# A change to a kernel

A Trainium2 kernel in raw Bass. Each change is traced through the code before it is run; then its result is given, and at the end why.

## The inputs

From the reference program:

~~~python
D_MODEL = 1024
BATCH = 1
SEQ = 256
DEPTH = 2
HEAD_DIM = 64
N_MIX_HEADS = 12
SWA_KV_HEADS = 3
SWA_WINDOW = 128
DIL_GROUPS = ((128, 1), (512, 4), (2048, 16))
DIL_HEADS = 4
MAX_DIL = 16
N_MEM = 256
MEM_HEADS = 4
BLOCK = 128
N_BUCKETS = 32
MAX_DISTANCE = 2048
D_FF = 3584
N_EXPERTS = 8
TOP_K = 2
EPS = 1e-5
NEG = -1e30
SWA_IN = N_MIX_HEADS * HEAD_DIM + 2 * SWA_KV_HEADS * HEAD_DIM + MEM_HEADS * HEAD_DIM
DIL_IN = len(DIL_GROUPS) * 3 * DIL_HEADS * HEAD_DIM + MEM_HEADS * HEAD_DIM
SWA_CAT = N_MIX_HEADS * HEAD_DIM + MEM_HEADS * HEAD_DIM
DIL_CAT = DIL_HEADS * HEAD_DIM + MEM_HEADS * HEAD_DIM
kernel_name = "hybrid_swa_sink_dilated_moe_trunk"
_drawn_inputs = setup_inputs
def setup_inputs(seed: int = 0) -> dict:
    key = jax.random.key(seed)
    ks = iter(jax.random.split(key, 32))
    f32 = jnp.float32
    n_even, n_odd = (DEPTH + 1) // 2, DEPTH // 2
    def nrm(shape, scale):
        return jax.random.normal(next(ks), shape, f32) * scale
    def gain(shape):
        return 1.0 + nrm(shape, 0.02)
    d = D_MODEL
    return {
        "x": nrm((BATCH, SEQ, d), 1.0),
        "mem": nrm((BATCH, N_MEM, d), 1.0),
        "rel_bias_table": nrm((N_BUCKETS, N_MIX_HEADS), 0.2),
        "mem_norm": gain((d,)),
        "norm_mix": gain((DEPTH, d)),
        "norm_ffn": gain((DEPTH, d)),
        "final_norm": gain((d,)),
        "swa_w_in": nrm((n_even, d, SWA_IN), d ** -0.5),
        "swa_sinks": nrm((n_even, N_MIX_HEADS), 0.5),
        "swa_w_mem_kv": nrm((n_even, d, 2 * MEM_HEADS * HEAD_DIM), d ** -0.5),
        "swa_w_out": nrm((n_even, SWA_CAT, d), SWA_CAT ** -0.5),
        "dil_w_in": nrm((n_odd, d, DIL_IN), d ** -0.5),
        "dil_w_mem_kv": nrm((n_odd, d, 2 * MEM_HEADS * HEAD_DIM), d ** -0.5),
        "dil_w_out": nrm((n_odd, DIL_CAT, d), DIL_CAT ** -0.5),
        "ffn_gate": nrm((n_even, d, D_FF), d ** -0.5),
        "ffn_up": nrm((n_even, d, D_FF), d ** -0.5),
        "ffn_down": nrm((n_even, D_FF, d), D_FF ** -0.5),
        "router": nrm((n_odd, d, N_EXPERTS), d ** -0.5),
        "moe_gate": nrm((n_odd, N_EXPERTS, d, D_FF), d ** -0.5),
        "moe_up": nrm((n_odd, N_EXPERTS, d, D_FF), d ** -0.5),
        "moe_down": nrm((n_odd, N_EXPERTS, D_FF, d), D_FF ** -0.5),
    }
def setup_inputs(seed=0):
    import zlib
    import numpy as np
    out = dict(_drawn_inputs(seed))
    spreads = {}
    factors = {'mem_norm': 6.672,
     'norm_mix': 5.164,
     'final_norm': 7.513,
     'swa_sinks': 6.37,
     'norm_ffn': 3.579}
    for name, (base, spread) in spreads.items():
        noise = np.random.default_rng([zlib.crc32(name.encode()), seed]).standard_normal(out[name].shape)
        drawn = base * np.exp(spread * noise) if base else spread * noise
        out[name] = __import__('jax').numpy.asarray(drawn.astype(out[name].dtype))
    for name, factor in factors.items():
        out[name] = (out[name] * factor).astype(out[name].dtype)
    return out
~~~

## The kernel

This version passes the check below. Parts that the changes do not touch are left out, as marked.

~~~python
from contextlib import ExitStack
import numpy as np
import concourse.bass as bass
from concourse import mybir
F32 = mybir.dt.float32
F32R = mybir.dt.float32r
I32 = mybir.dt.int32
ACT = mybir.ActivationFunctionType
ALU = mybir.AluOpType
AX = mybir.AxisListType
P = 128
D = 1024
SEQ = 256
TILES = SEQ // P
KT = D // P
DFF = 3584
FCH = 512
STEPS = DFF // FCH
FT = FCH // P
NE = 8
HD = 64
NH = 12
MH = 4
ITEMS = NH + MH
# ... lines 25 to 27 left out
RAW = 6
CUT = 3
UNIT = 2048
SWA_IN = 1408
DIL_IN = 2560
MAX_OVER = (2 * SEQ) // (P + 1)
JOBS = NE + MAX_OVER
COLS = JOBS + 1
RLEN = 3 * P
CHUNKS = (
    [("mk0", 512, 8, 0), ("mk1", 512, 8, 0)]
    + [("si", min(512, SWA_IN - o), 8, o) for o in range(0, SWA_IN, 512)]
    + [("so", 512, 8, o) for o in range(0, D, 512)]
    + [("di", 512, 8, o) for o in range(0, DIL_IN, 512)]
    + [("do", 512, 4, o) for o in range(0, D, 512)]
# ... lines 43 to 45 left out
    first, n, ffn = [], 0, None
    for name, _, rows, _ in CHUNKS:
# ... lines 48 to 52 left out
FIRST, FFN0, MOE0 = plan_units()
C_SI, C_SO, C_DI, C_DO = 2, 5, 7, 12
ACT_EV = [sum(CHUNKS[i][0] not in ("so", "do") for i in range(c + 1)) for c in range(len(CHUNKS))]
DVE_EV = [sum(2 if CHUNKS[i][0] in ("so", "do") else 1 for i in range(c + 1)) for c in range(len(CHUNKS))]
TR_BANKS = [4, 4, 4, 4, 4, 2, 4]
TR0 = [sum(TR_BANKS[:i]) for i in range(len(TR_BANKS) + 1)]
T_MEM, T_MIX0, T_CAT0, T_FFN0, T_MIX1, T_CAT1, T_ROUTE = range(7)
XT_FREE = [0, FIRST[C_SI], FIRST[C_SO], FFN0, FIRST[C_DI], FIRST[C_DO]]
# ... lines 61 to 86 left out
def wait(eng, sem, value):
    if not isinstance(value, int) or value > 0:
        eng.wait_ge(sem, value)
def free(ap, *dims):
    return bass.AP(ap.tensor, ap.offset, [list(ap.ap[0])] + [list(d) for d in dims])
def trunk(nc, x, mem, rel_bias_table, mem_norm, norm_mix, norm_ffn, final_norm, swa_w_in, swa_sinks,
# ... lines 93 to 102 left out
    gains = [mem_norm, norm_mix[0, :], norm_ffn[0, :], norm_mix[1, :], norm_ffn[1, :], final_norm]
    bias_rows = [nc.dram_tensor(f"bias_rows_{i}", (NH, RLEN), F32, kind="Internal").ap() for i in range(2)]
    ctx = ExitStack()
    with ctx:
        def sb(name, shape, dt=F32, scope=ctx):
            return scope.enter_context(nc.sbuf_tensor(name, shape, dt))
        def sem(name):
            return ctx.enter_context(nc.semaphore(name))
        raw = sb("raw", [P, RAW, UNIT])
        whi = sb("whi", [P, CUT, UNIT], F32R)
        wlo = sb("wlo", [P, CUT, UNIT], F32R)
        h = sb("h", [P, TILES, D])
        hn = sb("hn", [P, TILES, D])
        xhi = sb("xhi", [P, KT, SEQ], F32R)
        xlo = sb("xlo", [P, KT, SEQ], F32R)
        gain = sb("gain", [P, 2, D])
        memkv = sb("memkv", [P, 2, TILES, 512])
# ... lines 120 to 122 left out
        ident, anti, before, ones, iota = (mats[:, i * P:(i + 1) * P] for i in range(5))
        tri, eps, expert_no = mats[:, 640:704], mats[:, 704:705], mats[:, 705:713]
        ssq, std, rstd = stats[:, 0:12], stats[:, 16:28], stats[:, 32:44]
        with ExitStack() as mix:
            proj = sb("proj", [P, TILES, DIL_IN], scope=mix)
            bias = sb("bias", [P, NH, SEQ], scope=mix)
            qk = sb("qk", [HD, 2, 512], scope=mix)
            probs = sb("probs", [P, 2, 512], scope=mix)
            probsT = sb("probsT", [P, 2, 512], scope=mix)
            oraw = sb("oraw", [P, TILES, ITEMS, HD], scope=mix)
            sm = sb("sm", [P, 512], scope=mix)
        with ExitStack() as glu:
# ... lines 135 to 148 left out
            rt = sb("rt", [P, 1024], scope=glu)
            rw = sb("rw", [P, KT, NE], scope=glu)
            pos = sb("pos", [P, TILES, COLS], scope=glu)
# ... lines 152 to 157 stand in the diff
        xtf = memkv[:, :, :, :].rearrange("p l t c -> p (l t c)").rearrange("p (k t) -> p k t", k=KT)
        ps = ctx.enter_context(nc.psum_tensor("ps", [P, 8, 512], F32))
# ... lines 160 to 166 stand in the diff
            sem("table_one"), sem("rows_mm"), sem("rows_sb"), sem("rows_out"), sem("bias_in"))
        sq_done, std_done, rstd_done, hn_done = sem("sq_done"), sem("std_done"), sem("rstd_done"), sem("hn_done")
        tr_done, xhi_ready, xlo_ready = sem("tr_done"), sem("xhi_ready"), sem("xlo_ready")
        chunk_done, ev_act, ev_dve, y0_done = sem("chunk_done"), sem("ev_act"), sem("ev_dve"), sem("y0_done")
        qkT_done, qk_ready, s_done, nmr_done, nm_ready = (
            sem("qkT_done"), sem("qk_ready"), sem("s_done"), sem("nmr_done"), sem("nm_ready"))
        p_ready, pT_done, pT_ready, o_done, o_out = (
            sem("p_ready"), sem("pT_done"), sem("pT_ready"), sem("o_done"), sem("o_out"))
        fexp_in, fexp_out, cat_done = sem("fexp_in"), sem("fexp_out"), sem("cat_done")
        dve_chain = sem("dve_chain")
# ... lines 177 to 183 left out
        pick_ready, gx_done, put_done, gxhi, gxlo, put_out, put_now = (
            sem("pick_ready"), sem("gx_done"), sem("put_done"), sem("gxhi"), sem("gxlo"), sem("put_out"),
            sem("put_now"))
        yhi_ready, ylo_ready, sc_done, h_added = sem("yhi_ready"), sem("ylo_ready"), sem("sc_done"), sem("h_added")
# ... lines 188 to 199 left out
        B_U, B_G, B_Y = (0, 1), (2, 3), ((4, 5), (6, 7))
        B_X, B_PUT, B_SC = (6, 7), 3, (1, 3, 6, 7)
# ... lines 202 to 217 left out
        def _(sp):
            for t in range(TILES):
                sp.dma_start(hn[:, t, :], mem[0, t * P:(t + 1) * P, :]).then_inc(mem_in[t], 16)
            def load(c, rounds, src):
                wait(sp, lo_ready, c + RAW * rounds - RAW + 1)
                dst = raw[:, c % RAW, 0:span(c)].rearrange("p (k f) -> p k f", k=src.shape[-2])
                sp.dma_start(dst, src).then_inc(raw_full[c % RAW], 16)
            def load_chunks(lo, hi):
                for k in range(lo, hi):
                    name, width, rows_, off = CHUNKS[k]
                    for i in range(rows_ // 4):
# ... lines 229 to 234 stand in the diff
            with sp.Fori(1, STEPS) as s:
                for i in range(4):
                    load(FFN0 - 2 + i, s, ffn_in[i // 2][:, i % 2 * 4:i % 2 * 4 + 4, bass.ds(s * FCH, FCH)])
# ... lines 238 to 263 left out
            for t in range(TILES):
                sp.wait_ge(hn_done, 2 * 5 + t + 1)
                sp.dma_start(out[0, t * P:(t + 1) * P, :], hn[:, t, :]).then_inc(out_done, 16)
            sp.wait_ge(out_done, 16 * TILES)
        @block.gpsimd
        def _(pool):
            def load_gain(k):
                if k >= 2:
                    pool.wait_ge(hn_done, 2 * (k - 2) + 2)
# ... lines 273 to 280 stand in the diff
            pool.dma_start(bias_rows[0], rows[0:NH, 0, :]).then_inc(rows_out, 16)
            for g in range(3):
                pool.dma_start(bias_rows[1][4 * g:4 * g + 4, :], rows[0:4, 1 + g, :]).then_inc(rows_out, 16)
            pool.wait_ge(rows_out, 64)
# ... lines 285 to 299 left out
        def _(act):
# ... lines 301 to 307 left out
            def cut_upto(n):
                while nxt[0] < n:
                    cut(nxt[0], 0)
                    nxt[0] += 1
# ... lines 312 to 315 left out
            def norm_root(k, t, src):
                wait(act, sq_done, 2 * k + t)
                act.activation(squares[:, :], src[:, t, :], ACT.Square,
                               accum_out=ssq[:, 2 * k + t:2 * k + t + 1]).then_inc(sq_done, 1)
                act.wait_ge(sq_done, 2 * k + t + 1)
# ... lines 321 to 327 stand in the diff
            def chunk_out(c, dst):
                cut_upto(FIRST[c] + CHUNKS[c][2] // 4 + 2)
                act.wait_ge(chunk_done, c + 1)
                act.activation(dst, ps[:, 4 + 2 * (c % 2), 0:CHUNKS[c][1]], ACT.Copy).then_inc(ev_act, 1)
            def attention(layer):
                base = ITEMS * layer
                for n in range(ITEMS + 1):
                    if n < ITEMS:
                        act.wait_ge(qkT_done, base + n + 1)
                        wait(act, s_done, base + n - 1)
                        act.activation(qk[:, n % 2, :], ps[0:HD, 0, :], ACT.Copy).then_inc(qk_ready, 1)
# ... lines 339 to 369 left out
            for t in range(TILES):
                xT_hi(T_MEM, t)
                cut_upto(t + 1)
            act.wait_ge(x_in, 16)
# ... lines 374 to 390 stand in the diff
            preload(ACT.Sqrt)
            cut_upto(FFN0 + 1)
            for t in range(TILES):
                act.wait_ge(ev_dve, DVE_EV[C_SO + 1] - 1 + t)
# ... lines 395 to 422 left out
            for c in range(C_DI, C_DO):
                chunk_out(c, proj[:, 0, CHUNKS[c][3]:CHUNKS[c][3] + CHUNKS[c][1]])
            attention(1)
# ... lines 426 to 435 stand in the diff
                    act.activation(part(xtf, half, t), four(b), ACT.Copy).then_inc(xtf_ready, 1)
            for t in range(TILES):
                act.wait_ge(hn_done, 9 + t)
                act.activation(nhi[:, t, :], hn[:, t, :], ACT.Copy).then_inc(nhi_ready, 1)
            preload(ACT.Exp)
            cut_upto(MOE0 + 3)
# ... lines 442 to 451 stand in the diff
            def y_hi(prev):
                act.wait_ge(units_done, prev * FFN_UNITS + FFN_UNITS + MOE0)
# ... lines 454 to 466 stand in the diff
                    y_hi(prev)
                    for i in range(2, 6):
                        cut(MOE0 + i, r)
                glu_silu(0, r + EV_MOE, units_done, r * 6 + MOE0 + 4)
                if not first:
                    act.wait_ge(sc_done, 4 * prev + 4)
                act.wait_ge(put_out, 2 * job + 2)
                act.activation(put[:, :], put_next[:, :], ACT.Copy).then_inc(put_now, 1)
                act.activation(gate[:, :], gate_next[:, :], ACT.Copy).then_inc(put_now, 1)
                glu_thi(0, r + EV_MOE, r * 6 + MOE0 + 4)
                with act.Fori(1, STEPS) as s:
                    rs = s + job * STEPS
                    for i in range(4):
                        cut(MOE0 + i, rs)
                    glu_silu(0, rs + EV_MOE, units_done, rs * 6 + MOE0 + 2)
# ... lines 482 to 498 stand in the diff
            nxt = [0]
            chain = [0]
            def link(ins):
                chain[0] += 1
                ins.then_inc(dve_chain, 1)
                dve.wait_ge(dve_chain, chain[0])
            def cut(c, rounds):
                dve.wait_ge(hi_ready, c + RAW * rounds + 1)
                n = span(c)
                dve.tensor_tensor(wlo[:, c % CUT, 0:n], raw[:, c % RAW, 0:n], whi[:, c % CUT, 0:n].bitcast(F32),
                                  ALU.subtract).then_inc(lo_ready, 1)
            def cut_upto(n):
                while nxt[0] < n:
                    cut(nxt[0], 0)
                    nxt[0] += 1
            def norm(k, t, src):
# ... lines 515 to 521 stand in the diff
                for b, half in token_banks(op, t):
                    dve.wait_ge(xhi_ready, TR0[op] + b + 1)
                    dve.tensor_tensor(part(xlo, half, t), four(b), part(xhi, half, t).bitcast(F32), ALU.subtract)\
                        .then_inc(xlo_ready, 1)
            def chunk_out(c, dst):
                cut_upto(FIRST[c] + CHUNKS[c][2] // 4 + 2)
                dve.wait_ge(units_done, FIRST[c] + CHUNKS[c][2] // 4)
                dve.tensor_copy(dst, ps[:, 5 + 2 * (c % 2), 0:CHUNKS[c][1]]).then_inc(ev_dve, 1)
            def chunk_add(c, t):
                cols = slice(CHUNKS[c][3], CHUNKS[c][3] + 512)
                if t == 0:
                    dve.wait_ge(chunk_done, c + 1)
                else:
                    dve.wait_ge(units_done, FIRST[c] + CHUNKS[c][2] // 4)
                dve.tensor_tensor(h[:, t, cols], h[:, t, cols], ps[:, 4 + 2 * (c % 2) + t, :], ALU.add)\
                    .then_inc(ev_dve, 1)
            nm = sm[:, 32:64].rearrange("p (q i) -> p q i", q=2)
            den = sm[:, 64:96].rearrange("p (q i) -> p q i", q=2)
            wts = sm[:, 96:128].rearrange("p (q i) -> p q i", q=2)
            def attention(layer, factors, weights):
                base = ITEMS * layer
                for n in range(1, ITEMS + 2):
                    i = n - 1
                    if i < ITEMS:
# ... lines 546 to 562 left out
                        dve.tensor_scalar(free(sm[:, 32 + i:33 + i], (16, 2)), free(sm[:, i:i + 1], (16, 2)), -0.125,
                                          None, ALU.mult).then_inc(nm_ready, 1)
                    i = n - 2
                    if 0 <= i < ITEMS:
                        dve.wait_ge(pT_done, base + i + 1)
                        wait(dve, o_done, base + i - 1)
                        w = 384 if i < NH else 512
                        dve.tensor_copy(probsT[:, i % 2, 0:w], ps[:, 1 + (base + i) % 2, 0:w]).then_inc(pT_ready, 1)
                    if n in (6, 10, 14):
                        g = (n - 6) // 4
                        dve.wait_ge(o_done, 4 * (4 * layer + g + 1))
                        dve.tensor_copy(oraw[:, :, 4 * g:4 * g + 4, :].rearrange("p q i d -> p q (i d)"),
# ... lines 575 to 583 stand in the diff
                    .then_inc(cat_done, 1)
            def factors0():
                f = sm[:, 128:152].rearrange("p (q i) -> p q i", q=2)
# ... lines 587 to 594 left out
            def weights0():
                f = sm[:, 128:152].rearrange("p (q i) -> p q i", q=2)
                es = sm[:, 152:176].rearrange("p (q i) -> p q i", q=2)
                tmp = sm[:, 200:224].rearrange("p (q i) -> p q i", q=2)
                dve.wait_ge(fexp_out, 1)
# ... lines 600 to 610 stand in the diff
                link(dve.tensor_tensor(low, nm[:, :, 0:4], nm[:, :, 4:8], ALU.min))
                link(dve.tensor_tensor(low, low, nm[:, :, 8:12], ALU.min))
                for g in range(3):
                    last = dve.tensor_tensor(f[:, :, g, :], low, nm[:, :, 4 * g:4 * g + 4], ALU.subtract)
                last.then_inc(fexp_in, 1)
            def weights1():
                f = sm[:, 128:152].rearrange("p (q g i) -> p q g i", q=2, g=3)
                tmp = sm[:, 200:224].rearrange("p (q g i) -> p q g i", q=2, g=3)
                tot = sm[:, 184:192].rearrange("p (q i) -> p q i", q=2)
                dve.wait_ge(fexp_out, 2)
                link(dve.tensor_tensor(sm[:, 200:224].rearrange("p (q i) -> p q i", q=2),
                                       sm[:, 128:152].rearrange("p (q i) -> p q i", q=2), den[:, :, 0:NH], ALU.mult))
                link(dve.tensor_tensor(tot, tmp[:, :, 0, :], tmp[:, :, 1, :], ALU.add))
# ... lines 624 to 638 stand in the diff
            def glu_tlo(t, ev):
                dve.wait_ge(thi_ready, ev + 1)
                dve.tensor_tensor(tlo[:, :, t * P:(t + 1) * P], ps[:, B_G[t], :].rearrange("p (k t) -> p k t", k=FT),
# ... lines 642 to 645 left out
            for t in range(TILES):
                xT_lo(T_MEM, t)
                cut_upto(t + 1)
# ... lines 649 to 663 stand in the diff
            for t in range(TILES):
                chunk_add(C_SO, t)
# ... lines 666 to 691 left out
            def ffn_add(t):
# ... lines 693 to 696 left out
                for b in range(2):
                    dve.tensor_tensor(h[:, t, b * 512:(b + 1) * 512], h[:, t, b * 512:(b + 1) * 512],
                                      ps[:, B_Y[t][b], :], ALU.add).then_inc(ffn_added, 1)
# ... lines 700 to 705 left out
            xT_lo(T_MIX1, 1)
            for c in range(C_DI, C_DO):
# ... lines 708 to 722 stand in the diff
            dve.memset(zero[:, :].bitcast(F32), 0.0).then_inc(zero_set, 1)
            dve.memset(pos[:, :, :], -1.0)
# ... lines 725 to 733 left out
            top, tot = rt[:, 352:354], rt[:, 354:356]
# ... lines 735 to 766 left out
            def table_of_jobs():
# ... lines 768 to 779 left out
                for t in range(TILES):
# ... lines 781 to 784 left out
                    link(dve.tensor_tensor(pr, oh3, free(comb[:, t, 0:1], (0, MAX_OVER), (1, NE)), ALU.mult))
                    link(dve.tensor_reduce(comb[:, t, NE:JOBS], pr, AX.X, ALU.add))
# ... lines 787 to 793 stand in the diff
                for t in range(TILES):
                    dve.tensor_scalar(pick[:, t, :], iota, pos[:, t, bass.ds(q, 1)], None, ALU.is_equal)\
                        .then_inc(pick_ready, 1)
            def gather_lo(q):
                for b in range(2):
                    dve.wait_ge(gxhi, 2 * q + b + 1)
                    dve.tensor_tensor(xlo[:, 4 * b:4 * b + 4, 0:P], four(B_X[b]),
                                      xhi[:, 4 * b:4 * b + 4, 0:P].bitcast(F32), ALU.subtract).then_inc(gxlo, 1)
            def y_lo(prev):
                for b in range(2):
                    dve.wait_ge(yhi_ready, 2 * prev + 1 + b)
                    dve.scalar_tensor_tensor(ylo[:, b * 512:(b + 1) * 512], ps[:, B_Y[0][b], :], gate[:, 0:1],
                                             yhi[:, b * 512:(b + 1) * 512].bitcast(F32), ALU.mult, ALU.subtract)\
                        .then_inc(ylo_ready, 1)
            def add_scattered(prev):
                for n in range(4):
                    dve.wait_ge(sc_done, 4 * prev + 1 + n)
# ... lines 811 to 831 stand in the diff
                    add_scattered(prev)
                glu_tlo(0, r + EV_MOE)
                with dve.Fori(1, STEPS) as s:
                    rs = s + job * STEPS
                    for i in range(4):
                        cut(MOE0 + i, rs)
                    glu_mul(0, rs + EV_MOE)
# ... lines 839 to 855 stand in the diff
        def _(pe):
            def three(dst, ahi, alo, bhi, blo, start, stop):
                pe.matmul(dst, ahi, bhi, start=start, stop=False)
                pe.matmul(dst, ahi, blo, start=False, stop=False)
                return pe.matmul(dst, alo, bhi, start=False, stop=stop)
            def transpose_x(op, t):
                turned = op in (T_CAT0, T_CAT1)
                for b, half in token_banks(op, t):
                    for j in range(4):
                        kt = 4 * half + j
                        dst, src = ps[:, b, j * P:(j + 1) * P], hn[:, t, kt * P:(kt + 1) * P]
# ... lines 867 to 871 left out
            def norm_transposed(k, op, t):
                pe.wait_ge(hn_done, 2 * k + t + 1)
                transpose_x(op, t)
            def chunk(c, op=None, between=None):
                _, width, rows_, _ = CHUNKS[c]
                if c >= 2:
                    pe.wait_ge(ev_act, ACT_EV[c - 2])
                    pe.wait_ge(ev_dve, DVE_EV[c - 2])
                n_units = rows_ // 4
                if op is None:
                    order = [(i, t) for i in range(n_units) for t in range(TILES)]
                else:
                    order = [(i, t) for t in range(TILES) for i in range(n_units)]
                for step, (i, t) in enumerate(order):
                    u = FIRST[c] + i
                    pe.wait_ge(lo_ready, u + 1)
                    if op is not None:
                        pe.wait_ge(xlo_ready, TR0[op] + t * n_units + i + 1)
                    dst = ps[:, 4 + 2 * (c % 2) + t, 0:width]
                    for j in range(4):
                        kt = 4 * i + j
                        cols = slice(j * width, (j + 1) * width)
                        last = three(dst, xhi[:, kt, t * P:(t + 1) * P], xlo[:, kt, t * P:(t + 1) * P],
                                     whi[:, u % CUT, cols], wlo[:, u % CUT, cols], kt == 0, kt == 4 * n_units - 1)
                    if t == TILES - 1:
                        last.then_inc(units_done, 1)
                    elif i == n_units - 1:
                        last.then_inc(chunk_done, 1)
                    if step == 0 and between is not None:
                        between()
            def attention(layer):
                base = ITEMS * layer
                for n in range(ITEMS + 3):
# ... lines 905 to 914 left out
                    if 0 <= i < ITEMS:
# ... lines 916 to 919 left out
                        for qb in range(TILES):
                            nk = w0 if qb == 0 else SEQ
                            dst = ps[:, bank, qb * w0:qb * w0 + nk]
# ... lines 923 to 948 left out
            def in_tile(c, rounds, t, bank, half):
                for j in range(4):
                    kt = 4 * half + j
                    cols = slice(j * FCH, (j + 1) * FCH)
# ... lines 953 to 955 left out
            def unit_in(c, rounds, tiles, bank, half, first_tile_done=None):
                pe.wait_ge(lo_ready, c + RAW * rounds + 1)
                for t in range(tiles):
                    last = in_tile(c, rounds, t, bank, half)
                    if first_tile_done is not None and t == 0:
                        last.then_inc(first_tile_done, 1)
                last.then_inc(units_done, 1)
            def out_tile(c, t, half, final):
                for j in range(2):
                    ft = 2 * half + j
                    for b in range(2):
                        cols = slice(j * D + b * 512, j * D + b * 512 + 512)
# ... lines 968 to 981 left out
            def products_in(c, rounds, tiles, ev=None):
                for i in range(2):
                    unit_in(c + i, rounds, tiles, B_U, i)
                if ev is not None:
                    pe.wait_ge(tlo_ready, ev)
                unit_in(c + 2, rounds, tiles, B_G, 0)
                unit_in(c + 3, rounds, tiles, B_G, 1, g_done if tiles > 1 else None)
# ... lines 989 to 991 left out
                        pe.matmul(ps[:, B_Y[t][b], :], zero[:, 0:P], zero[:, :], start=True, stop=False)
            pe.wait_ge(const_in, 16)
# ... lines 994 to 999 stand in the diff
            for g in range(4):
                n = NH if g == 0 else 4
# ... lines 1002 to 1015 stand in the diff
            def mixed_transposed(layer, op, t):
                pe.wait_ge(cat_done, 2 * layer + t + 1)
                transpose_x(op, t)
# ... lines 1019 to 1022 left out
            for t in range(TILES):
                for i in range(2):
                    pe.wait_ge(lo_ready, FFN0 + i + 1)
# ... lines 1026 to 1044 left out
            for t in range(TILES):
                for i in range(2):
# ... lines 1047 to 1049 left out
                    if t == 1:
                        last.then_inc(units_done, 1)
# ... lines 1052 to 1055 left out
            for c in range(C_DI + 1, C_DO):
                chunk(c)
            pe.wait_ge(ev_act, ACT_EV[C_DO - 1])
# ... lines 1059 to 1066 stand in the diff
                for kt in range(KT):
                    if kt % 4 == 0:
                        pe.wait_ge(xtf_ready, 2 * t + kt // 4 + 1)
# ... lines 1070 to 1078 left out
            pe.matmul(ps[:, B_RANK, NE:2 * NE], before, sel[1], start=False, stop=True).then_inc(rank_done, 1)
            def gather(q):
                pe.wait_ge(pick_ready, 2 * q + 2)
                for kt in range(KT):
                    dst = ps[:, B_X[kt // 4], kt % 4 * P:(kt % 4 + 1) * P]
                    for n, (t, part) in enumerate([(t, part) for t in range(TILES) for part in (nhi, nlo)]):
# ... lines 1085 to 1090 stand in the diff
                for t in range(TILES):
# ... lines 1092 to 1114 stand in the diff
                with pe.Fori(1, STEPS) as s:
                    rs = s + job * STEPS
                    products_in(MOE0 - 2, rs, 1, rs + EV_MOE)
                    unit_out(MOE0 + 2, rs, 1, 0)
                    hidden_t(0, rs + EV_MOE)
# ... lines 1120 to 1126 stand in the diff
            pe.wait_ge(nlo_ready, 2)
            pe.wait_ge(zero_set, 2)
# ... lines 1129 to 1139 stand in the diff
def kernel(**inputs):
    import concourse.bacc as bacc
    from concourse.bass_utils import run_bass_kernel_spmd
# ... lines 1143 to 1152 left out
~~~

## The check

Each version is built for the chip and then run in the instruction-level simulator with its race detector on. The run must end, and the outputs must be finite and agree with the reference within bounds. A version can fail by a data race, a semaphore race, a deadlock, NaN or inf, wrong values, a read of memory that it has not written, or a refusal by the build. The simulator fills memory that was never written with NaN and refuses most reads of bytes that still belong to an earlier tile.

## Change 1, to the kernel above

~~~diff
--- before.py
+++ after.py
@@ -152,6 +152,7 @@
             comb = sb("comb", [P, TILES, COLS], scope=glu)
             jobs_i = sb("jobs_i", [1, 8], I32, scope=glu)
         with ExitStack() as early:
+            sb("under_proj", [P, TILES, DIL_IN], scope=early)
             onehot = sb("onehot", [33, 4, RLEN], scope=early)
             table = sb("table", [33, NH], scope=early)
             rows = sb("rows", [NH, 4, RLEN], scope=early)
@@ -160,7 +161,7 @@
         x_in, const_in, out_done = sem("x_in"), sem("const_in"), sem("out_done")
         mem_in = [sem("mem_in0"), sem("mem_in1")]
         onehot_in, table_in, sink_in, rw_in = sem("onehot_in"), sem("table_in"), sem("sink_in"), sem("rw_in")
-        gain_in = [sem("gain_in0"), sem("gain_in1")]
+        gain_in, x_gain_in = [sem("gain_in0"), sem("gain_in1")], sem("x_gain_in")
         raw_full = [sem(f"raw_full{i}") for i in range(RAW)]
         hi_ready, lo_ready, units_done = sem("hi_ready"), sem("lo_ready"), sem("units_done")
         table_one, rows_mm, rows_sb, rows_out, bias_in = (
@@ -229,6 +230,8 @@
                         load(FIRST[k] + i, 0, chunk_w[name][:, 4 * i:4 * i + 4, off:off + width])
             load_chunks(0, 1)
             sp.dma_start(h[:, :, :], x[0].rearrange("(t p) d -> p t d", p=P)).then_inc(x_in, 16)
+            sp.dma_start(gain[:, 1, :], bass.AP(gains[1].tensor, gains[1].offset, [[0, P], [1, D]]))\
+                .then_inc(x_gain_in, 16)
             load_chunks(1, C_DI)
             for i in range(4):
                 load(FFN0 + i, 0, ffn_in[i // 2][:, i % 2 * 4:i % 2 * 4 + 4, 0:FCH])
@@ -273,8 +276,6 @@
                 pool.dma_start(gain[:, k % 2, :], bass.AP(gains[k].tensor, gains[k].offset, [[0, P], [1, D]]))\
                     .then_inc(gain_in[k % 2], 16)
             load_gain(0)
-            pool.wait_ge(hn_done, 2)
-            load_gain(1)
             pool.dma_start(sm[:, 496:508], bass.AP(swa_sinks.tensor, swa_sinks.offset, [[0, P], [1, NH]]))\
                 .then_inc(sink_in, 16)
             pool.wait_ge(rows_sb, 4)
@@ -321,7 +322,8 @@
                 act.activation(std[:, 2 * k + t:2 * k + t + 1], ssq[:, 2 * k + t:2 * k + t + 1], ACT.Sqrt, bias=eps,
                                scale=1.0 / D).then_inc(std_done, 1)
             def xT_hi(op, t):
-                wait(act, units_done, XT_FREE[op])
+                if (op, t) != (T_MIX0, 0):
+                    wait(act, units_done, XT_FREE[op])
                 for b, half in token_banks(op, t):
                     act.wait_ge(tr_done, TR0[op] + b + 1)
                     act.activation(part(xhi, half, t), four(b), ACT.Copy).then_inc(xhi_ready, 1)
@@ -374,17 +376,19 @@
             for t in range(TILES):
                 norm_root(1, t, h)
             chunk_out(0, memkv[:, 0, 0, :])
+            act.wait_ge(chunk_done, 2)
+            xT_hi(T_MIX0, 0)
+            chunk_out(1, memkv[:, 1, 0, :])
+            xT_hi(T_MIX0, 1)
+            chunk_out(C_SI, proj[:, 0, 0:CHUNKS[C_SI][1]])
             act.wait_ge(rows_mm, 1)
             for g in range(4):
                 n = NH if g == 0 else 4
                 act.activation(rows[0:n, g, :], ps[0:n, g, 0:RLEN], ACT.Copy, scale=8.0).then_inc(rows_sb, 1)
-            chunk_out(1, memkv[:, 1, 0, :])
-            for t in range(TILES):
-                xT_hi(T_MIX0, t)
             preload(ACT.Exp)
+            for c in range(C_SI + 1, C_SO):
+                chunk_out(c, proj[:, 0, CHUNKS[c][3]:CHUNKS[c][3] + CHUNKS[c][1]])
             act.wait_ge(rows_out, 64)
-            for c in range(C_SI, C_SO):
-                chunk_out(c, proj[:, 0, CHUNKS[c][3]:CHUNKS[c][3] + CHUNKS[c][1]])
             attention(0)
             for t in range(TILES):
                 xT_hi(T_CAT0, t)
@@ -426,10 +430,11 @@
             for t in range(TILES):
                 xT_hi(T_CAT1, t)
             preload(ACT.Sqrt)
+            cut_upto(MOE0 + 1)
+            for t in range(TILES):
+                act.wait_ge(ev_dve, DVE_EV[-1] - 2 + 2 * t)
+                norm_root(4, t, h)
             cut_upto(MOE0 + 2)
-            for t in range(TILES):
-                act.wait_ge(ev_dve, DVE_EV[-1] - 1 + t)
-                norm_root(4, t, h)
             for t in range(TILES):
                 for b, half in token_banks(T_ROUTE, t):
                     act.wait_ge(tr_done, TR0[T_ROUTE] + b + 1)
@@ -442,10 +447,11 @@
             act.wait_ge(top_in, 1)
             act.activation(rt[:, 160:176], rt[:, 160:176], ACT.Exp).then_inc(top_exp, 1)
             preload(ACT.Silu)
-            def gather_out(q):
+            def gather_hi(q):
                 for b in range(2):
                     act.wait_ge(gx_done, 2 * q + b + 1)
                     act.activation(xhi[:, 4 * b:4 * b + 4, 0:P], four(B_X[b]), ACT.Copy).then_inc(gxhi, 1)
+            def gather_put(q):
                 act.wait_ge(put_done, q + 1)
                 act.activation(put_next[:, :], ps[:, B_PUT, 0:SEQ], ACT.Copy).then_inc(put_out, 1)
                 act.activation(gate_next[:, :], ps[:, B_PUT, SEQ:SEQ + 1], ACT.Copy).then_inc(put_out, 1)
@@ -454,13 +460,14 @@
                 for b in range(2):
                     act.activation(yhi[:, b * 512:(b + 1) * 512], ps[:, B_Y[0][b], :], ACT.Copy, scale=gate[:, 0:1])\
                         .then_inc(yhi_ready, 1)
-            def expert(prev=None):
+            def expert(prev=None, final=False):
                 first = prev is None
                 job = 0 if first else prev + 1
                 r = job * STEPS
                 if first:
                     for i in range(3, 6):
                         cut(MOE0 + i, 0)
+                    gather_put(0)
                 else:
                     for i in range(2):
                         cut(MOE0 + i, r)
@@ -482,17 +489,20 @@
                     for i in range(2):
                         cut(MOE0 + 4 + i, rs)
                     glu_thi(0, rs + EV_MOE, rs * 6 + MOE0 + 4)
-                gather_out(job + 1)
-            gather_out(0)
+                if not final:
+                    gather_hi(job + 1)
+                    gather_put(job + 1)
+            gather_hi(0)
             expert()
             act.wait_ge(table_ready, 1)
-            more = act.value_load(jobs_i[0:1, 0:1], min_val=NE - 1, max_val=JOBS - 1)
-            with act.Fori(0, more) as prev:
+            middle = act.value_load(jobs_i[0:1, 0:1], min_val=NE - 2, max_val=JOBS - 2)
+            with act.Fori(0, middle) as prev:
                 expert(prev)
+            expert(middle, True)
             preload(ACT.Sqrt)
-            y_hi(more)
-            for t in range(TILES):
-                act.wait_ge(h_added, 4 * more + 2 + 2 * t)
+            y_hi(middle + 1)
+            for t in range(TILES):
+                act.wait_ge(h_added, 4 * middle + 6 + 2 * t)
                 norm_root(5, t, h)
         @block.vector
         def _(dve):
@@ -515,7 +525,10 @@
                 dve.wait_ge(std_done, 2 * k + t + 1)
                 dve.reciprocal(rstd[:, 2 * k + t:2 * k + t + 1], std[:, 2 * k + t:2 * k + t + 1]).then_inc(rstd_done, 1)
                 dve.wait_ge(rstd_done, 2 * k + t + 1)
-                dve.wait_ge(gain_in[k % 2], 16 * (k // 2 + 1))
+                if k == 1:
+                    dve.wait_ge(x_gain_in, 16)
+                else:
+                    dve.wait_ge(gain_in[k % 2], 16 * (k // 2 + 1 - k % 2))
                 dve.scalar_tensor_tensor(hn[:, t, :], src[:, t, :], rstd[:, 2 * k + t:2 * k + t + 1],
                                          gain[:, k % 2, :], ALU.mult, ALU.mult).then_inc(hn_done, 1)
             def xT_lo(op, t):
@@ -575,9 +588,11 @@
                                         ps[:, 6 + g % 2, :].rearrange("p (q c) -> p q c", q=2)).then_inc(o_out, 1)
                     if n == ITEMS - 1:
                         factors()
-                weights()
+                    if n == ITEMS:
+                        weights()
+                link(dve.reciprocal(wts[:, :, NH:], den[:, :, NH:]))
+            def memory_out(layer, t, dst):
                 dve.wait_ge(o_done, 4 * (4 * layer + 4))
-            def memory_out(t, dst):
                 dve.tensor_tensor(dst.rearrange("p (i d) -> p i d", i=MH),
                                   ps[:, 7, t * SEQ:(t + 1) * SEQ].rearrange("p (i d) -> p i d", i=MH),
                                   free(sm[:, 108 + 16 * t:109 + 16 * t], (1, MH), (0, HD)), ALU.mult)\
@@ -600,11 +615,7 @@
                 link(dve.tensor_tensor(tmp, f, den[:, :, 0:NH], ALU.mult))
                 link(dve.tensor_tensor(tmp, tmp, es, ALU.add))
                 link(dve.reciprocal(tmp, tmp))
-                dve.tensor_tensor(wts[:, :, 0:NH], f, tmp, ALU.mult)
-                link(dve.reciprocal(wts[:, :, NH:], den[:, :, NH:]))
-                for t in range(TILES):
-                    dve.tensor_tensor(hn[:, t, 0:NH * HD].rearrange("p (i d) -> p i d", i=NH), oraw[:, t, 0:NH, :],
-                                      free(sm[:, 96 + 16 * t:97 + 16 * t], (1, NH), (0, HD)), ALU.mult)
+                link(dve.tensor_tensor(wts[:, :, 0:NH], f, tmp, ALU.mult))
             def factors1():
                 f = sm[:, 128:152].rearrange("p (q g i) -> p q g i", q=2, g=3)
                 low = sm[:, 176:184].rearrange("p (q i) -> p q i", q=2)
@@ -624,15 +635,8 @@
                 link(dve.tensor_tensor(tot, tot, tmp[:, :, 2, :], ALU.add))
                 link(dve.reciprocal(tot, tot))
                 for g in range(3):
-                    dve.tensor_tensor(wts[:, :, 4 * g:4 * g + 4], f[:, :, g, :], tot, ALU.mult)
-                link(dve.reciprocal(wts[:, :, NH:], den[:, :, NH:]))
-                for t in range(TILES):
-                    last = dve.tensor_tensor(oraw[:, t, 0:NH, :], oraw[:, t, 0:NH, :],
-                                             free(sm[:, 96 + 16 * t:97 + 16 * t], (1, NH), (0, HD)), ALU.mult)
+                    last = dve.tensor_tensor(wts[:, :, 4 * g:4 * g + 4], f[:, :, g, :], tot, ALU.mult)
                 link(last)
-                o = oraw[:, :, :, :].rearrange("p t i d -> p t (i d)")
-                link(dve.tensor_tensor(hn[:, :, 0:256], o[:, :, 0:256], o[:, :, 256:512], ALU.add))
-                dve.tensor_tensor(hn[:, :, 0:256], hn[:, :, 0:256], o[:, :, 512:NH * HD], ALU.add)
             def glu_mul(t, ev):
                 dve.wait_ge(silu_ready, ev + 1)
                 dve.tensor_tensor(act_h[:, t, :], ps[:, B_U[t], :], silu[:, t, :], ALU.mult).then_inc(act_ready, 1)
@@ -649,15 +653,16 @@
             for t in range(TILES):
                 norm(1, t, h)
             chunk_out(0, memkv[:, 0, 1, :])
+            xT_lo(T_MIX0, 0)
             chunk_out(1, memkv[:, 1, 1, :])
-            for t in range(TILES):
-                xT_lo(T_MIX0, t)
-            dve.wait_ge(rows_out, 64)
+            xT_lo(T_MIX0, 1)
             for c in range(C_SI, C_SO):
                 chunk_out(c, proj[:, 1, CHUNKS[c][3]:CHUNKS[c][3] + CHUNKS[c][1]])
             attention(0, factors0, weights0)
             for t in range(TILES):
-                memory_out(t, hn[:, t, NH * HD:])
+                dve.tensor_tensor(hn[:, t, 0:NH * HD].rearrange("p (i d) -> p i d", i=NH), oraw[:, t, 0:NH, :],
+                                  free(sm[:, 96 + 16 * t:97 + 16 * t], (1, NH), (0, HD)), ALU.mult)
+                memory_out(0, t, hn[:, t, NH * HD:])
             for t in range(TILES):
                 xT_lo(T_CAT0, t)
             cut_upto(FIRST[C_SO + 1] + 2)
@@ -708,15 +713,19 @@
                 chunk_out(c, proj[:, 1, CHUNKS[c][3]:CHUNKS[c][3] + CHUNKS[c][1]])
             attention(1, factors1, weights1)
             for t in range(TILES):
-                memory_out(t, hn[:, t, 256:512])
+                link(dve.tensor_tensor(oraw[:, t, 0:NH, :], oraw[:, t, 0:NH, :],
+                                       free(sm[:, 96 + 16 * t:97 + 16 * t], (1, NH), (0, HD)), ALU.mult))
+                o = oraw[:, t, :, :].rearrange("p i d -> p (i d)")
+                link(dve.tensor_tensor(hn[:, t, 0:256], o[:, 0:256], o[:, 256:512], ALU.add))
+                dve.tensor_tensor(hn[:, t, 0:256], hn[:, t, 0:256], o[:, 512:NH * HD], ALU.add)
+                memory_out(1, t, hn[:, t, 256:512])
             for t in range(TILES):
                 xT_lo(T_CAT1, t)
-            cut_upto(MOE0)
-            for t in range(TILES):
-                chunk_add(C_DO, t)
-            cut_upto(MOE0 + 1)
+            chunk_add(C_DO, 0)
             chunk_add(C_DO + 1, 0)
             norm(4, 0, h)
+            cut_upto(MOE0 + 1)
+            chunk_add(C_DO, 1)
             chunk_add(C_DO + 1, 1)
             norm(4, 1, h)
             cut_upto(MOE0 + 2)
@@ -787,7 +796,7 @@
                 link(dve.tensor_tensor(pr, oh3, free(expert_no, (0, MAX_OVER), (1, NE)), ALU.mult))
                 dve.tensor_reduce(rt[:, 570:570 + MAX_OVER], pr, AX.X, ALU.add)
                 link(dve.tensor_reduce(rt[:, 569:570], over, AX.X, ALU.add))
-                link(dve.tensor_scalar(rt[:, 568:569], rt[:, 569:570], NE - 1.0, None, ALU.add))
+                link(dve.tensor_scalar(rt[:, 568:569], rt[:, 569:570], NE - 2.0, None, ALU.add))
                 dve.tensor_copy(jobs_i[0:1, 0:2 + MAX_OVER], rt[0:1, 568:570 + MAX_OVER]).then_inc(table_ready, 1)
             def build_pick(q):
                 wait(dve, put_done, q)
@@ -811,21 +820,22 @@
                     t, b = n // 2, n % 2
                     dve.tensor_tensor(h[:, t, b * 512:(b + 1) * 512], h[:, t, b * 512:(b + 1) * 512],
                                       ps[:, B_SC[n], :], ALU.add).then_inc(h_added, 1)
-            def expert(prev=None):
+            def expert(prev=None, final=False):
                 first = prev is None
                 job = 0 if first else prev + 1
                 r = job * STEPS
                 if first:
                     table_of_jobs()
-                    build_pick(1)
                     for i in range(3, 6):
                         cut(MOE0 + i, 0)
                     glu_mul(0, EV_MOE)
+                    build_pick(1)
                 else:
                     for i in range(2):
                         cut(MOE0 + i, r)
                     y_lo(prev)
-                    build_pick(job + 1)
+                    if not final:
+                        build_pick(job + 1)
                     for i in range(2, 6):
                         cut(MOE0 + i, r)
                     glu_mul(0, r + EV_MOE)
@@ -839,17 +849,19 @@
                     for i in range(2):
                         cut(MOE0 + 4 + i, rs)
                     glu_tlo(0, rs + EV_MOE)
-                gather_lo(job + 1)
+                if not final:
+                    gather_lo(job + 1)
             cut_upto(MOE0 + 3)
             combine_gates()
             gather_lo(0)
             expert()
             dve.wait_ge(table_ready, 1)
-            more = dve.value_load(jobs_i[0:1, 0:1], min_val=NE - 1, max_val=JOBS - 1)
-            with dve.Fori(0, more) as prev:
+            middle = dve.value_load(jobs_i[0:1, 0:1], min_val=NE - 2, max_val=JOBS - 2)
+            with dve.Fori(0, middle) as prev:
                 expert(prev)
-            y_lo(more)
-            add_scattered(more)
+            expert(middle, True)
+            y_lo(middle + 1)
+            add_scattered(middle + 1)
             for t in range(TILES):
                 norm(5, t, h)
         @block.tensor
@@ -994,6 +1006,11 @@
             for t in range(TILES):
                 norm_transposed(0, T_MEM, t)
             chunk(0, T_MEM)
+            def x_transposed():
+                for t in range(TILES):
+                    norm_transposed(1, T_MIX0, t)
+            chunk(1, T_MEM, x_transposed)
+            chunk(C_SI, T_MIX0)
             pe.wait_ge(onehot_in, 16)
             pe.wait_ge(table_in, 16)
             pe.wait_ge(table_one, 1)
@@ -1002,14 +1019,9 @@
                 heads = table[:, 0:NH] if g == 0 else table[:, 4 * g - 4:4 * g]
                 last = pe.matmul(ps[0:n, g, 0:RLEN], heads, onehot[:, g, :], start=True, stop=True)
             last.then_inc(rows_mm, 1)
-            def x_transposed():
-                pe.wait_ge(rows_sb, 4)
-                for t in range(TILES):
-                    norm_transposed(1, T_MIX0, t)
-            chunk(1, None, x_transposed)
-            pe.wait_ge(xlo_ready, TR0[T_MIX0 + 1])
-            for c in range(C_SI, C_SO):
+            for c in range(C_SI + 1, C_SO):
                 chunk(c)
+            pe.wait_ge(rows_sb, 4)
             pe.wait_ge(ev_act, ACT_EV[C_SO - 1])
             pe.wait_ge(ev_dve, DVE_EV[C_SO - 1])
             attention(0)
@@ -1059,8 +1071,21 @@
             pe.wait_ge(ev_dve, DVE_EV[C_DO - 1])
             attention(1)
             mixed_transposed(1, T_CAT1, 0)
-            chunk(C_DO, T_CAT1, lambda: mixed_transposed(1, T_CAT1, 1))
-            chunk(C_DO + 1)
+            pe.wait_ge(ev_act, ACT_EV[C_DO - 1])
+            pe.wait_ge(ev_dve, DVE_EV[C_DO - 1])
+            for t in range(TILES):
+                for c in (C_DO, C_DO + 1):
+                    u = FIRST[c]
+                    pe.wait_ge(lo_ready, u + 1)
+                    pe.wait_ge(xlo_ready, TR0[T_CAT1] + t + 1)
+                    for kt in range(4):
+                        cols = slice(kt * 512, (kt + 1) * 512)
+                        last = three(ps[:, 4 + 2 * (c % 2) + t, :], xhi[:, kt, t * P:(t + 1) * P],
+                                     xlo[:, kt, t * P:(t + 1) * P], whi[:, u % CUT, cols], wlo[:, u % CUT, cols],
+                                     kt == 0, kt == 3)
+                    last.then_inc(chunk_done if t == 0 else units_done, 1)
+                    if t == 0 and c == C_DO:
+                        mixed_transposed(1, T_CAT1, 1)
             pe.wait_ge(rw_in, 16)
             for t in range(TILES):
                 norm_transposed(4, T_ROUTE, t)
@@ -1085,6 +1110,7 @@
                         last = pe.matmul(dst, part[:, t, kt * P:(kt + 1) * P], pick[:, t, :], start=n == 0, stop=n == 3)
                     if kt % 4 == 3:
                         last.then_inc(gx_done, 1)
+            def gather_put(q):
                 for t in range(TILES):
                     pe.transpose(ps[:, B_PUT, t * P:(t + 1) * P], pick[:, t, :].bitcast(F32), ident)
                 pe.wait_ge(comb_ready, 1)
@@ -1092,23 +1118,31 @@
                     last = pe.matmul(ps[:, B_PUT, SEQ:SEQ + 1], pick[:, t, :].bitcast(F32), comb[:, t, bass.ds(q, 1)],
                                      start=t == 0, stop=t == 1)
                 last.then_inc(put_done, 1)
-            def scatter(prev):
+            def scatter(prev, final=False):
                 pe.wait_ge(put_now, 2 * prev + 2)
                 pe.wait_ge(ylo_ready, 2 * prev + 2)
-                pe.wait_ge(put_out, 2 * prev + 4)
+                if not final:
+                    pe.wait_ge(put_out, 2 * prev + 4)
                 for n in range(4):
                     t, b = n // 2, n % 2
                     pe.matmul(ps[:, B_SC[n], :], put[:, t * P:(t + 1) * P], yhi[:, b * 512:(b + 1) * 512],
                               start=True, stop=False)
                     pe.matmul(ps[:, B_SC[n], :], put[:, t * P:(t + 1) * P], ylo[:, b * 512:(b + 1) * 512],
                               start=False, stop=True).then_inc(sc_done, 1)
-            def expert(prev=None):
+            def expert(prev=None, final=False):
                 first = prev is None
                 job = 0 if first else prev + 1
                 r = job * STEPS
-                pe.wait_ge(gxlo, 2 * job + 2)
-                products_in(MOE0, r, 1)
-                if not first:
+                if first:
+                    for i in range(2):
+                        pe.wait_ge(gxlo, i + 1)
+                        unit_in(MOE0 + i, 0, 1, B_U, i)
+                    for i in range(2):
+                        unit_in(MOE0 + 2 + i, 0, 1, B_G, i)
+                    gather_put(0)
+                else:
+                    pe.wait_ge(gxlo, 2 * job + 2)
+                    products_in(MOE0, r, 1)
                     scatter(prev)
                 clear_y(1)
                 hidden_t(0, r + EV_MOE)
@@ -1120,7 +1154,9 @@
                     unit_out(MOE0 + 3, rs, 1, 1)
                 if not first:
                     pe.wait_ge(h_added, 4 * prev + 4)
-                gather(job + 1)
+                if not final:
+                    gather(job + 1)
+                    gather_put(job + 1)
                 pe.wait_ge(tlo_ready, r + EV_MOE + STEPS)
                 for i in range(2):
                     unit_out(MOE0 + FFN_UNITS - 2 + i, r, 1, i, True)
@@ -1129,11 +1165,11 @@
             gather(0)
             expert()
             pe.wait_ge(table_ready, 1)
-            more = pe.value_load(jobs_i[0:1, 0:1], min_val=NE - 1, max_val=JOBS - 1)
-            with pe.Fori(0, more) as prev:
+            middle = pe.value_load(jobs_i[0:1, 0:1], min_val=NE - 2, max_val=JOBS - 2)
+            with pe.Fori(0, middle) as prev:
                 expert(prev)
-            pe.wait_ge(gxlo, 2 * more + 4)
-            scatter(more)
+            expert(middle, True)
+            scatter(middle + 1, True)
 _INS = ["x", "mem", "rel_bias_table", "mem_norm", "norm_mix", "norm_ffn", "final_norm", "swa_w_in", "swa_sinks",
         "swa_w_mem_kv", "swa_w_out", "dil_w_in", "dil_w_mem_kv", "dil_w_out", "ffn_gate", "ffn_up", "ffn_down",
         "router", "moe_gate", "moe_up", "moe_down"]
~~~

### Trace

1. Hunks in order.
   - `under_proj` moves `onehot`, `table`, `rows` to 20480 B past the scope base.
   - `x_gain_in` is new; SP now loads `gain[:, 1, :]` for norm 1, and Pool drops `load_gain(1)`.
   - ACT `xT_hi` skips its `units_done` wait for (T_MIX0, 0). ACT, DVE and PE reorder mem chunk 1, x transposes, C_SI and the bias rows (banks 0-3).
   - Norm 4 takes new `ev_dve` values; C_DO and C_DO+1 are interleaved by token.
   - `weights()` moves to n == ITEMS, the memory reciprocal follows the loop, and the head scaling moves to the caller.
   - The MoE gather splits into hi and put; job 0's put goes after its products.
   - The last job is peeled as `expert(middle, True)`, with `jobs_i[0]` lowered by one.

2. Overlay. `proj` takes 2*2560*4 = 20480 B, so `under_proj` covers it exactly. After it come `onehot` 6144, `table` 48 and `rows` 6144, 12336 B in all. `bias` is 12288 B, so `rows` spills at least 48 B into `qk`. Can `qk` or `bias` be written too early? ACT writes `qk` in `attention(0)`, after `act.wait_ge(rows_out, 64)`. Pool waits `rows_out` 64 before its later work. DVE lost its `rows_out` wait, but it writes `proj`, `probs`, `probsT`, `oraw` and `sm`, all clear of these bytes. `sm[:, 496:508]` lies beyond 53248 B. No overlap is left unordered.

3. Gain. Slot 1 has no user before norm 1, so the SP load needs no wait. For k=3 Pool waits `hn_done` 4, past both reads of norm 1. Counts: k=3 gives 16*(1+1-1) = 16 and k=5 gives 32, matching two Pool loads; even k give 16, 32, 48.

4. T_MIX0 transposes on PE. Do they overwrite T_MEM data in banks 0-3? `chunk(0, T_MEM)` ended with a wait on `xlo_ready` 4, and DVE subtracts after ACT's copy, so both readers are finished. The dropped `rows_sb` wait concerned rows that now come later.

5. `xhi` token 0. ACT waits `chunk_done` 2. `chunk(1, T_MEM, ...)` runs tokens outermost, so that increment sits on the last token-0 matmul; the Trainium skill's TensorE page has matmuls completing in program order. Token 1 reads other columns. `xlo` follows through `xhi_ready`. Token 1 keeps the wait on `units_done` = FIRST[C_SI] = 4.

6. Does the new order deadlock? Chunk 1 needs units 2 and 3, cut in `chunk_out(0)` by `cut_upto(4)`. The waits inside ACT's cut are left out; slot reuse with CUT = 3 means unit 3 needs unit 0 done, which chunk 0 supplies. ACT then takes token 0, and in `chunk_out(1)` cuts units 4 and 5; unit 5 needs unit 2, finished in chunk 1 at t=1, i=0, independent of ACT. C_SI at t=0 wants `lo_ready` 5 and 6 and `xlo_ready` 5 and 6: DVE provides them in `xT_lo(T_MIX0, 0)` and `chunk_out(1)`. At t=1 it wants `xlo_ready` 7 and 8, issued before DVE's C_SI evacuation. Unit 7 needs unit 4, at C_SI t=1, i=0. Everything advances.

7. Bias rows. PE writes banks 0-3 after C_SI waited `xlo_ready` 8, so the transposes are consumed. ACT waits `rows_mm`; PE meanwhile uses banks 6, 7, 4, 5 for the remaining chunks. `pe.wait_ge(rows_sb, 4)` stands before `attention(0)` reuses the low banks.

8. Attention weights at n=16. Are the inputs complete? `fexp_in` is raised at n=15. DVE has waited `pT_done` through item 14, so `den` for items 0-11 is ordered. The place of ACT's factor exp is left out. If it follows ACT's whole loop, ACT needs `nm_ready` for item 15, which DVE issues earlier in the same trip, and no `pT_ready` above item 14; no cycle appears. `den[:, :, NH:]` is read only after n=17, which waits for item 15's `pT_done`.

9. Same-engine reads on DVE. `wts` in layer 0 is linked; layer 1 links the last of three in-order writes; the memory reciprocal is linked. The Vector page warns that a read after write can be stale without a semaphore; the scaled `oraw[:, t]` and the first `hn` add are both linked. `memory_out` waits `o_done` 4*(4*layer+4) before bank 7, and its `cat_done` follows all `hn` writes of that token.

10. C_DO pair. Banks are 4 and 6 at t=0, 5 and 7 at t=1. Bank 7 was read by `memory_out`; `xlo_ready` for T_CAT1 comes after both calls on DVE. `chunk_done` becomes 13 then 14, as `chunk_add(c, 0)` expects; `units_done` rises once per chunk at t=1. Both weight units stay in separate slots. DVE adds both t=0 halves (total-2), then both t=1 halves (total); ACT's `DVE_EV[-1] - 2 + 2 * t` matches. ACT first cuts only MOE0, whose slot is free before the pair, so `norm(4, 0)` cannot stall on it.

11. MoE job 0. PE waits `gxlo` 1, then 2, each covering the half it reads. Units MOE0+2 and +3 follow, then `gather_put(0)` into bank 3. ACT cuts up to MOE0+5, needing unit MOE0+2, then waits `put_done` 1, then runs silu. DVE's `build_pick(1)` after `glu_mul` waits `put_done` 1, so `pick` is not overwritten under PE. Does PE's `gather_put(1)` overwrite bank 3 before ACT reads it? Silu follows ACT's put copies, DVE's product follows silu, and PE's hidden transposes and the `tlo_ready` waits follow those. Ordered.

12. Loop counts. With no overflow `middle` = 6: trips 0-5 are jobs 1-6, the peeled call is job 7, eight in all. A middle trip, prev=2, is job 3 and gathers 4. Gathers and picks reach middle+1, the peeled job. In it `scatter(middle)` waits `put_out` 2*middle+4, exactly what middle+2 puts give. PE then waits `h_added` 4*middle+4, freeing banks 1, 3, 6, 7 for `scatter(middle + 1, True)`. ACT's final 4*middle+6 and +8 equal the last job's adds. The range 6 to 9 fits NE-2 to JOBS-2.

13. SP's job loop is in left-out lines. Should SP read `jobs_i[0]`, it would now load one job fewer. The table also holds the overflow count in column 1 and the experts from column 2, both unchanged; nothing printed shows SP using column 0.

14. Weighing: no printed line yields a fault. The riskiest new access is the early `xhi` token-0 overwrite, closed by `act.wait_ge(chunk_done, 2)`. What remains is the unseen SP loop and cut waits. The forecast is a pass.

Verdict before the run: it passes the check (chance of passing: 84 in 100).

### Result

The version passed the check.

## Why change 1 passed

A near version failed with a data race:

~~~text
RaceCondition: Single-core race (core 0)
WRITE(qk) without proper synchronization with prior op READ(rows) that updates rows_out to 64, but this WRITE only waited on rows_out >= 0. The prior op is SDMA packets on SWDGE queue 0 (qPoolDynamic) engines 0,1,2,3 (#5 on engine 0).
Prior Instruction I-441 :  PL DMACopy out=[dt.float32@bias_rows_1_set+3072:[[384, 4], [1, 384]]] in=[dt.float32@rows_set+1152:[[1536, 4], [1, 384]]] queue=qPoolDynamic mode=Copy oob_is_err=True cce_op=AluOpType.bypass single_packet=False ant_dge_precooked=False  update:S[rows_out]+=16
[cut]
~~~

From that version to this one:

~~~diff
--- before.py
+++ after.py
@@ -389,4 +389,5 @@
             for c in range(C_SI + 1, C_SO):
                 chunk_out(c, proj[:, 0, CHUNKS[c][3]:CHUNKS[c][3] + CHUNKS[c][1]])
+            act.wait_ge(rows_out, 64)
             attention(0)
             for t in range(TILES):
@@ -826,8 +827,8 @@
                 if first:
                     table_of_jobs()
-                    build_pick(1)
                     for i in range(3, 6):
                         cut(MOE0 + i, 0)
                     glu_mul(0, EV_MOE)
+                    build_pick(1)
                 else:
                     for i in range(2):
~~~

The easiest place to break is the new overlay. `sb("under_proj", [P, TILES, DIL_IN], scope=early)` pushes `onehot`, `table` and `rows` past `proj`. By the printed shapes that is 20480 B, then 6144 + 48 + 6144 = 12336 B, against 12288 B for `bias`, so at least the last 48 B of `rows` lie under `qk`.

Pool's DMAs into `bias_rows` read `rows`, while ACT's first act in `attention(0)` is to write `qk[:, n % 2, :]`. ACT's `act.wait_ge(rows_out, 64)` before `attention(0)` orders the two: each of the four DMAs adds 16, so 64 means all have finished.

The near version lacks that line. Its message names exactly this pair: WRITE(qk) against READ(rows) by a `bias_rows_1` DMA that raises `rows_out` to 64, with the write having waited only for `rows_out >= 0`. The rule, that only a DMA's full semaphore count shows it finished, is the Trainium skill's DMA page.

The near version also has `build_pick(1)` before the cuts and `glu_mul`. Now `gather_put(0)` follows job 0's products, and those need the cuts. With `wait(dve, put_done, q)` first, DVE would likely hold back `lo_ready` for unit MOE0+3, which PE needs before that put: a likely deadlock, not run alone.

On a chip. No chip run of this version is shown, and a pass in the simulator leaves that open.

The trace in hindsight. The forecast was right. Step 2 decided it: it found the spill of `rows` into `qk` and closed it with `act.wait_ge(rows_out, 64)`, the line whose absence the near version's message reports. Step 11 covers the other differing line, `build_pick(1)` after `glu_mul`, but argues only that `pick` is not overwritten and does not reach the circular wait that the old place would likely form. Step 6 rests partly on the left-out cut waits, step 8 on the unseen place of the factor exp, step 13 on SP's left-out job loop; the pass settles those for the simulator's run only.

To carry over. When a change shifts overlaid buffers, add up both scopes in bytes and check that each engine writing a newly overlapped buffer waits, itself or through another engine that has waited, for the full semaphore count of the DMAs still reading the old one. When a put moves after the products, check that no engine feeding those products waits for it first.
